# A change to a kernel

A Trainium2 kernel in Tile. Each change is traced through the code before it is run; then its result is given, and at the end why.

## The inputs

From the reference program:

~~~python
D_MODEL = 1024
BATCH = 1
SEQ = 512
DEPTH = 1
N_HEADS = 8
HEAD_DIM = 64
V_DIM = 2 * HEAD_DIM
QK_WIDTH = N_HEADS * 2 * HEAD_DIM
ATTN_WIDTH = N_HEADS * V_DIM
LRU_WIDTH = D_MODEL
LRU_BLOCKS = 8
LRU_BLOCK = LRU_WIDTH // LRU_BLOCKS
CONV_WIDTH = 4
LRU_C = 8.0
D_FF = 4 * D_MODEL
N_BUCKETS = 32
MAX_DISTANCE = 128
Q_BLOCK = 128
EPS = 1e-6
IN_WIDTH = 3 * QK_WIDTH // 2 * 0 + QK_WIDTH + QK_WIDTH + ATTN_WIDTH + 2 * LRU_WIDTH + 2 * D_MODEL
kernel_name = 'hybrid_diffattn_rglru_gated_block'
_drawn_inputs = setup_inputs
def setup_inputs(seed: int = 0) -> dict:
    key = jax.random.key(seed)
    ks = jax.random.split(key, 24)
    f32 = jnp.float32
    nrm = lambda k, shape, scale: jax.random.normal(k, shape, f32) * scale
    gain = lambda k, shape: 1.0 + 0.05 * jax.random.normal(k, shape, f32)
    x = jax.random.normal(ks[0], (BATCH, SEQ, D_MODEL), f32)
    u = jax.random.uniform(ks[15], (DEPTH, LRU_WIDTH), f32, minval=0.9, maxval=0.999)
    a0 = u ** (1.0 / LRU_C)
    lru_lambda = jnp.log(a0) - jnp.log1p(-a0)
    return {
        'x': x,
        'norm_mix_g': gain(ks[1], (DEPTH, D_MODEL)),
        'w_in': nrm(ks[2], (DEPTH, D_MODEL, IN_WIDTH), D_MODEL ** -0.5),
        'q_norm_g': gain(ks[3], (DEPTH, HEAD_DIM)),
        'k_norm_g': gain(ks[4], (DEPTH, HEAD_DIM)),
        'lambda_q1': nrm(ks[5], (DEPTH, HEAD_DIM), 0.1),
        'lambda_k1': nrm(ks[6], (DEPTH, HEAD_DIM), 0.1),
        'lambda_q2': nrm(ks[7], (DEPTH, HEAD_DIM), 0.1),
        'lambda_k2': nrm(ks[8], (DEPTH, HEAD_DIM), 0.1),
        'subln_g': gain(ks[9], (DEPTH, V_DIM)),
        'conv_w': nrm(ks[10], (DEPTH, CONV_WIDTH, LRU_WIDTH), CONV_WIDTH ** -0.5),
        'conv_b': nrm(ks[11], (DEPTH, LRU_WIDTH), 0.02),
        'w_rg_a': nrm(ks[12], (DEPTH, LRU_BLOCKS, LRU_BLOCK, LRU_BLOCK), LRU_BLOCK ** -0.5),
        'b_rg_a': nrm(ks[13], (DEPTH, LRU_BLOCKS, LRU_BLOCK), 0.02),
        'w_rg_x': nrm(ks[14], (DEPTH, LRU_BLOCKS, LRU_BLOCK, LRU_BLOCK), LRU_BLOCK ** -0.5),
        'b_rg_x': nrm(ks[16], (DEPTH, LRU_BLOCKS, LRU_BLOCK), 0.02),
        'lru_lambda': lru_lambda,
        'w_proj_attn': nrm(ks[17], (DEPTH, ATTN_WIDTH, D_MODEL), ATTN_WIDTH ** -0.5),
        'w_proj_rnn': nrm(ks[18], (DEPTH, LRU_WIDTH, D_MODEL), LRU_WIDTH ** -0.5),
        'w_out': nrm(ks[19], (DEPTH, D_MODEL, D_MODEL), D_MODEL ** -0.5),
        'norm_mlp_g': gain(ks[20], (DEPTH, D_MODEL)),
        'w_up': nrm(ks[21], (DEPTH, D_MODEL, D_FF), D_MODEL ** -0.5),
        'w_down': nrm(ks[22], (DEPTH, D_FF, D_MODEL), D_FF ** -0.5),
        'rel_bias': nrm(ks[23], (N_BUCKETS, N_HEADS), 0.5),
    }
def setup_inputs(seed=0):
    import zlib
    import numpy as np
    out = dict(_drawn_inputs(seed))
    spreads = {}
    factors = {'k_norm_g': 2.701, 'lambda_q1': 64.0, 'lambda_k2': 3.396, 'b_rg_a': 64.0, 'b_rg_x': 39.255}
    for name, (base, spread) in spreads.items():
        noise = np.random.default_rng([zlib.crc32(name.encode()), seed]).standard_normal(out[name].shape)
        drawn = base * np.exp(spread * noise) if base else spread * noise
        out[name] = __import__('jax').numpy.asarray(drawn.astype(out[name].dtype))
    for name, factor in factors.items():
        out[name] = (out[name] * factor).astype(out[name].dtype)
    return out
~~~

## The kernel

This version passes the check below. Lines that stand in the diff are not repeated here, as marked.

~~~python
import math
from contextlib import ExitStack
import numpy as np
import concourse.bass as bass
import concourse.tile as tile
from concourse import mybir
from concourse.masks import make_identity
from concourse._compat import with_exitstack
F32 = mybir.dt.float32
F32R = mybir.dt.float32r
I32 = mybir.dt.int32
AF = mybir.ActivationFunctionType
ALU = mybir.AluOpType
AX = mybir.AxisListType
P = 128
S = 512
DM = 1024
NT = S // P
KT = DM // P
NH = 8
DFF = 4096
EPS = 1e-6
LAMBDA_INIT = 0.8 - 0.6 * math.exp(0.0)
NBUCKET = 32
TW = 640
MASKED = -1e30
C_CW, C_CB, C_BA, C_BX, C_LM, C_QG, C_KG, C_SG = 0, 32, 40, 48, 56, 64, 65, 66
NSM = 67
@with_exitstack
def tile_block(ctx: ExitStack, tc: tile.TileContext, x, w_in, w_rga, w_rgx, w_pa, w_pr, w_o,
               w_up, w_dn, rel_bias, smalls, lamv, g_mix, g_mlp, onehot, out):
    nc = tc.nc
    cp = ctx.enter_context(tc.tile_pool(name="cp", bufs=1))
    dp = ctx.enter_context(tc.tile_pool(name="dp", bufs=1, space=bass.MemoryType.DRAM))
# ... lines 35 to 52 stand in the diff
        return wload(w[k0 * P:(k0 + 4) * P, c0:c0 + 256].rearrange("(k p) c -> p k c", p=P), 4, 256)
    def wrows(w, k0, c0):
        return wload(w[k0 * P:(k0 + 2) * P, c0:c0 + 512].rearrange("(k p) c -> p k c", p=P), 2, 512)
    def mm3(o, l, r, first, last):
        T.matmul(o, l[0], r[0], start=first, stop=False)
        T.matmul(o, l[0], r[1], start=False, stop=False)
        T.matmul(o, l[1], r[0], start=False, stop=last)
    def split(hi, lo, src, scale=None):
        if scale is None:
            A.copy(hi, src)
            V.tensor_tensor(out=lo, in0=src, in1=hi.bitcast(F32), op=ALU.subtract)
# ... lines 64 to 71 stand in the diff
                kk = 4 * u + k
                r = acts(kk)
# ... lines 74 to 80 stand in the diff
    G.memset(ones, 1.0)
    mhalf = cp.tile([P, 16], F32, name="mhalf")
    G.memset(mhalf, -0.5)
    def rstd_of(dst, ss, n, width):
        t = sm.tile([P, width], F32, tag="ms", name="ms")
# ... lines 86 to 98 stand in the diff
            d = [z[:, 4 * g:4 * g + 4, t * P:(t + 1) * P] for z in dst]
            split(d[0], d[1], pv)
    smt = cp.tile([P, NSM], F32, name="smt")
    with tc.tile_pool(name="p1", bufs=1) as p1:
        gb = p1.tile([P, DM], F32, name="gb")
        xs = []
        for t in range(NT):
            xt = p1.tile([P, DM], F32, tag="x", name="x", bufs=4)
            nc.sync.dma_start(xt, x[t * P:(t + 1) * P, :])
            xs.append(xt)
            if t == 0:
                G.dma_start(gb, g_mix.broadcast_to([P, DM]))
                G.dma_start(smt, smalls)
        for t in range(NT):
# ... lines 113 to 119 stand in the diff
        ts = slice(t * P, (t + 1) * P)
        return hT[0][:, k, ts], hT[1][:, k, ts]
    qg = cp.tile([P, 1], F32, name="qg")
    V.tensor_scalar(out=qg, in0=smt[:, C_QG:C_QG + 1], scalar1=0.125, scalar2=None, op0=ALU.mult)
    kg = smt[:, C_KG:C_KG + 1]
    sg = cp.tile([P, 1], F32, name="sg")
    V.tensor_scalar(out=sg, in0=smt[:, C_SG:C_SG + 1], scalar1=1.0 - LAMBDA_INIT, scalar2=None, op0=ALU.mult)
    hb = cp.tile([P, 16], F32, name="hb")
    V.tensor_scalar(out=hb, in0=smt[:, C_BA:C_BA + 16], scalar1=0.5, scalar2=None, op0=ALU.mult)
    lneg = cp.tile([P, 1], F32, name="lneg")
    sp = cp.tile([P, 3, KT], F32, name="sp")
    with tc.tile_pool(name="p2", bufs=1) as p2:
        lt = p2.tile([P, 2, 2, 64], F32, name="lt")
        G.dma_start(lt, lamv.rearrange("(o a b c) -> o a b c", o=1, a=2, b=2).broadcast_to([P, 2, 2, 64]))
        pr = p2.tile([P, 2, 64], F32, name="pr")
        V.tensor_tensor(out=pr, in0=lt[:, :, 0, :], in1=lt[:, :, 1, :], op=ALU.mult)
        ls = p2.tile([P, 2], F32, name="ls")
        V.tensor_reduce(out=ls, in_=pr, axis=AX.X, op=ALU.add)
        le = p2.tile([P, 2], F32, name="le")
        A.activation(le, ls, AF.Exp)
        V.scalar_tensor_tensor(out=lneg, in0=le[:, 1:2], scalar=-LAMBDA_INIT, in1=le[:, 0:1], op0=ALU.add, op1=ALU.subtract)
        lam = smt[:, C_LM:C_LM + KT]
        def t8(n):
            return p2.tile([P, KT], F32, name=n, tag=n)
        ab, e, den, s, s2, po, tmp, mx = (t8(n) for n in ("ab", "e", "den", "s", "s2", "po", "tmp", "mx"))
        A.activation(ab, lam, AF.Abs)
        A.activation(e, ab, AF.Exp, scale=-1.0)
        V.tensor_scalar(out=den, in0=e, scalar1=2.0, scalar2=None, op0=ALU.add)
        V.reciprocal(tmp, den)
        V.tensor_tensor(out=s, in0=e, in1=tmp, op=ALU.mult)
        V.tensor_tensor(out=s2, in0=s, in1=s, op=ALU.mult)
        V.memset(po, 1.0 / 17.0)
        for j in range(7, -1, -1):
            V.tensor_tensor(out=tmp, in0=po, in1=s2, op=ALU.mult)
            V.tensor_scalar(out=po, in0=tmp, scalar1=1.0 / (2 * j + 1), scalar2=None, op0=ALU.add)
        V.tensor_tensor(out=tmp, in0=po, in1=s, op=ALU.mult)
        V.tensor_scalar(out=mx, in0=lam, scalar1=-1.0, scalar2=0.0, op0=ALU.mult, op1=ALU.max)
        V.scalar_tensor_tensor(out=den, in0=tmp, scalar=2.0, in1=mx, op0=ALU.mult, op1=ALU.add)
        V.tensor_scalar(out=sp[:, 0, :], in0=den, scalar1=-4.0, scalar2=None, op0=ALU.mult)
        V.tensor_scalar(out=sp[:, 1, :], in0=den, scalar1=2.0, scalar2=None, op0=ALU.mult)
        oh = p2.tile([64, TW], F32, name="oh")
        G.dma_start(oh, onehot)
        rb = p2.tile([64, 32], F32, name="rb")
        G.memset(rb, 0.0)
        G.memset(rb[32:33, :], MASKED)
        G.dma_start(rb[0:NBUCKET, 0:NH], rel_bias)
        tb = p2.tile([32, TW], F32, name="tb")
        for c0, n in ((0, 512), (512, 128)):
            ps = psum("at")
            T.matmul(ps[:32, :n], rb, oh[:, c0:c0 + n], start=True, stop=True)
            V.tensor_copy(tb[:, c0:c0 + n], ps[:32, :n])
        tdram = dp.tile([NH, TW], F32, name="tdram")
        nc.sync.dma_start(tdram, tb[:NH, :])
        trep = dp.tile([NH, P * TW], F32, name="trep")
        nc.sync.dma_start(trep.rearrange("h (r y) -> h r y", r=P), tdram.rearrange("h (o y) -> h o y", o=1).broadcast_to([NH, P, TW]))
    rdram = dp.tile([NH, S], F32, name="rdram")
    es_act = ExitStack()
# ... lines 177 to 291 stand in the diff
            for a, (x0, y0) in enumerate(((0, 0), (0, 1), (1, 0))):
# ... lines 293 to 390 stand in the diff
    h2T = [fin.tile([P, KT, S], F32R, tag=f"h2T{j}", name=f"h2T{j}") for j in range(2)]
    x2, ss2 = [], []
    for t in range(NT):
        xt = fin.tile([P, DM], F32, tag="x2", name="x2", bufs=4)
# ... lines 395 to 404 stand in the diff
            mm3(ps[t], (mT[k][0][:, ts], mT[k][1][:, ts]), (u[0][:, k % 2, :], u[1][:, k % 2, :]), k == 0, k == KT - 1)
        if half == 0:
# ... lines 407 to 439 stand in the diff
                q = fin.tile([P, S], F32, tag="rsq", name="rsq", bufs=2)
                A.activation(q, r, AF.Square)
                f = 2 * j + c
                if f < 8:
                    u = fin.tile([P, 2, S], F32R, tag="up", name="up", bufs=11)
# ... lines 445 to 468 stand in the diff
    nf = np.maximum(n, 1).astype(np.float32)
    large = 16 + (np.log(nf / np.float32(16)) / np.float32(math.log(8.0)) * np.float32(16)).astype(np.int32)
    b = np.where(n < 16, n, np.minimum(large, NBUCKET - 1))
    oh = np.zeros((64, TW), np.float32)
    for y in range(TW):
        oh[b[y] if d[y] >= 0 else NBUCKET, y] = 1.0
    return oh
def kernel(**inputs):
    import concourse.bacc as _bacc
    from concourse.bass_utils import run_bass_kernel_spmd as _run
    g = {k: np.asarray(v) for k, v in inputs.items()}
    pt = lambda a: a.reshape(-1, KT, P).transpose(2, 0, 1).reshape(P, -1)
    smalls = np.concatenate([
        pt(g["conv_w"][0]), pt(g["conv_b"]), pt(g["b_rg_a"].reshape(1, DM)), pt(g["b_rg_x"].reshape(1, DM)), pt(g["lru_lambda"]),
        np.tile(g["q_norm_g"][0], 2).reshape(P, 1), np.tile(g["k_norm_g"][0], 2).reshape(P, 1), g["subln_g"][0].reshape(P, 1)], axis=1)
    lamv = np.concatenate([g["lambda_q1"][0], g["lambda_k1"][0], g["lambda_q2"][0], g["lambda_k2"][0]])
    ins = dict(x=g["x"][0], w_in=g["w_in"][0], w_rga=g["w_rg_a"][0], w_rgx=g["w_rg_x"][0], w_pa=g["w_proj_attn"][0],
               w_pr=g["w_proj_rnn"][0], w_o=g["w_out"][0], w_up=g["w_up"][0], w_dn=g["w_down"][0], rel_bias=g["rel_bias"],
               smalls=smalls, lamv=lamv, g_mix=g["norm_mix_g"], g_mlp=g["norm_mlp_g"], onehot=_onehot())
    nc = _bacc.Bacc("TRN2", target_bir_lowering=False, num_devices=1)
    arrays, args = {}, []
    for name, a in ins.items():
        a = np.ascontiguousarray(a)
        arrays[f"in_{name}_dram"] = a
        args.append(nc.dram_tensor(f"in_{name}_dram", a.shape, mybir.dt.from_np(a.dtype), kind="ExternalInput").ap())
    args.append(nc.dram_tensor("out_0_dram", (S, DM), F32, kind="ExternalOutput").ap())
    with tile.TileContext(nc) as tc:
        tile_block(tc, *args)
    r = _run(nc, [arrays], core_ids=[0])
    return r.results[0]["out_0_dram"].reshape(1, S, DM)
~~~

## The check

Each version is built for the chip and then run in the instruction-level simulator with its race detector on. The run must end, and the outputs must be finite and agree with the reference within bounds. A version can fail by a data race, a semaphore race, a deadlock, NaN or inf, wrong values, a read of memory that it has not written, or a refusal by the build. The simulator fills memory that was never written with NaN and refuses most reads of bytes that still belong to an earlier tile. Tile gives a tile its slot at its first write; tiles of one tag take their slots in the order in which the code first writes them, while other ready work may be reordered; a deadlock over slots is found when the kernel is built. The race detector takes semaphore waits and drains, with what follows from them, as order. Queue order serves between TensorE's matmuls and transposes, except in the row-tile case below; on another engine it does not order a compute instruction's write after an earlier compute instruction's read, whatever the distance. It also counts as data races, when nothing orders them, two engines on one PSUM bank and 32-partition quadrant, reads included; two matmuls from different row tiles of one tiling mode into one bank and quadrant; and two Pool instructions in which different Q7 cores both read or both write the same 16 partitions, the cores being counted from each operand's start partition. A wait on an engine's compute instruction covers its earlier compute instructions. Most reads of SBUF or PSUM bytes last written under another tensor's name are refused, padding included.

## Change 1, to the kernel above

~~~diff
--- before.py
+++ after.py
@@ -35,18 +35,23 @@
     wp = ctx.enter_context(tc.tile_pool(name="wp", bufs=3))
     hp = ctx.enter_context(tc.tile_pool(name="hp", bufs=1))
     sm = ctx.enter_context(tc.tile_pool(name="sm", bufs=4))
-    pp = ctx.enter_context(tc.tile_pool(name="pp", bufs=4, space=bass.MemoryType.PSUM))
+    es_ps = ExitStack()
+    def psum_pool(name):
+        es_ps.close()
+        return es_ps.enter_context(tc.tile_pool(name=name, bufs=1, space=bass.MemoryType.PSUM, reuse_waits="tile"))
+    pp = psum_pool("ppa")
+    nb = {"acc": 3, "at": 5}
     V, A, G, T = nc.vector, nc.scalar, nc.gpsimd, nc.tensor
     def psum(tag):
-        return pp.tile([P, 512], F32, tag=tag, name=tag)
+        return pp.tile([P, 512], F32, tag=tag, name=tag, bufs=nb[tag])
     WOFF = 400
     def wload(src, a, b):
         with tc.high_priority(offset=WOFF):
-            raw = wp.tile([P, a, b], F32, tag="wraw", name="wraw")
+            raw = wp.tile([P, a, b], F32, tag="wraw", name="wraw", bufs=2)
             nc.sync.dma_start(raw, src)
-            hi = wp.tile([P, a, b], F32R, tag="whi", name="whi")
+            hi = wp.tile([P, a, b], F32R, tag="whi", name="whi", bufs=4)
             A.copy(hi, raw)
-            lo = wp.tile([P, a, b], F32R, tag="wlo", name="wlo")
+            lo = wp.tile([P, a, b], F32R, tag="wlo", name="wlo", bufs=4)
             V.tensor_tensor(out=lo, in0=raw, in1=hi.bitcast(F32), op=ALU.subtract)
         return hi, lo
     def wcols(w, k0, c0):
@@ -64,8 +69,8 @@
         else:
             A.activation(hi, src, AF.Copy, scale=scale)
             V.scalar_tensor_tensor(out=lo, in0=src, scalar=scale, in1=hi.bitcast(F32), op0=ALU.mult, op1=ALU.subtract)
-    def cols_proj(w, c0, acts, tag="acc"):
-        ps = [psum(tag), psum(tag)]
+    def cols_proj(w, c0, acts, done):
+        ps = [psum("acc"), psum("acc")]
         for u in range(2):
             hi, lo = wcols(w, 4 * u, c0)
             for k in range(4):
@@ -74,7 +79,22 @@
                 for c in range(2):
                     cs = slice(c * P, (c + 1) * P)
                     mm3(ps[c], (hi[:, k, cs], lo[:, k, cs]), r, kk == 0, kk == KT - 1)
-        return ps
+                if kk == KT - 1:
+                    done(ps)
+                yield 1.3
+    def run(g):
+        for _ in g:
+            pass
+    def weave(main, filler):
+        for want in main:
+            while want > 0:
+                got = next(filler, None)
+                if got is None:
+                    break
+                want -= got
+    def chain(*gs):
+        for g in gs:
+            yield from g
     ident = cp.tile([P, P], F32, name="ident")
     make_identity(nc, ident)
     ones = cp.tile([P, 1], F32, name="ones")
@@ -86,13 +106,15 @@
         V.tensor_scalar(out=t, in0=ss, scalar1=1.0 / n, scalar2=EPS, op0=ALU.mult, op1=ALU.add)
         G.tensor_tensor(out=dst, in0=t, in1=mhalf[:, :width], op=ALU.pow)
     hT = [hp.tile([P, KT, S], F32R, tag=f"hT{j}", name=f"hT{j}") for j in range(2)]
-    def norm_T(xt, ss, gb, t, dst, pool):
+    def norm_a(xt, ss, gb, pool):
         rs = sm.tile([P, 1], F32, tag="rs1", name="rs1")
         rstd_of(rs, ss, DM, 1)
         xn = pool.tile([P, DM], F32, tag="xn", name="xn", bufs=2)
         V.scalar_tensor_tensor(out=xn, in0=xt, scalar=rs, in1=gb, op0=ALU.mult, op1=ALU.mult)
+        return xn
+    def norm_b(xn, t, dst, tag):
         for g in range(2):
-            ps = psum("at")
+            ps = psum(tag)
             for b in range(4):
                 T.transpose(out=ps[:, b * P:(b + 1) * P], in_=xn[:, (4 * g + b) * P:(4 * g + b + 1) * P], identity=ident)
             pv = ps.rearrange("p (b q) -> p b q", b=4)
@@ -113,7 +135,7 @@
             ss = sm.tile([P, 1], F32, tag="ss1", name="ss1")
             sq = p1.tile([P, DM], F32, tag="sq", name="sq")
             A.activation(sq, xs[t], AF.Square, accum_out=ss)
-            norm_T(xs[t], ss, gb, t, hT, p1)
+            norm_b(norm_a(xs[t], ss, gb, p1), t, hT, "at")
     def h_act(k):
         return hT[0][:, k, :], hT[1][:, k, :]
     def h_tok(k, t):
@@ -177,115 +199,77 @@
     actp = es_act.enter_context(tc.tile_pool(name="actp", bufs=16, side="right", reuse_waits="tile"))
     es_at = ExitStack()
     wk = es_at.enter_context(tc.tile_pool(name="wk", bufs=1, reuse_waits="tile"))
-    qp = wk
     toep = []
     for h in range(NH):
         th_ = wk.tile([P, S], F32, tag=f"toep{h}", name=f"toep{h}")
         t0 = trep[h:h + 1, :]
         G.dma_start(th_, bass.AP(tensor=t0.tensor, offset=t0.offset + 127, ap=[[TW - 1, P], [1, S]]))
         toep.append(th_)
+    PT = []
+    for half in range(2):
+        PT.append([wk.tile([P, 2 + 2 * half, 256], F32R, name=f"pt{half}{z}", tag=f"pt{half}{z}") for z in range(2)])
+        for z in range(2):
+            G.memset(PT[half][z][:, 1 + 2 * half, 0:P].bitcast(F32), 0.0)
     def unit(name, dt=F32R):
         return actp.tile([P, 2, S], dt, tag="unit", name=name)
-    R, aT = [None] * KT, [None] * NH
+    R, aT, mT = [None] * KT, [None] * NH, [None] * KT
+    tgr, tga = [None] * KT, [None] * KT
     OQ, OK_, OV, OX, OG, OGA, OGR = (j * DM for j in range(7))
-    def rnn_chunk(j, rp):
-        def w2(name, dt=F32, bufs=1):
-            return rp.tile([P, S], dt, tag=name, name=name, bufs=bufs)
-        graw = rp.tile([P, 2, 2, P], F32, tag="graw", name="graw")
-        for z, wsrc in enumerate((w_rga, w_rgx)):
-            nc.sync.dma_start(graw[:, z], wsrc[2 * j:2 * j + 2].rearrange("n e f -> e n f"))
-        gw = [rp.tile([P, 2, 2, P], F32R, tag=f"gw{z}", name=f"gw{z}") for z in range(2)]
-        split(gw[0], gw[1], graw)
-        px = cols_proj(w_in, OX + 256 * j, h_act)
-        pg = cols_proj(w_in, OG + 256 * j, h_act)
-        for c in range(2):
-            t = 2 * j + c
-            p = px[c]
-            xc = w2("xc", bufs=2)
-            cw = lambda tap: smt[:, C_CW + 8 * tap + t:C_CW + 8 * tap + t + 1]
-            A.activation(xc, p, AF.Identity, scale=cw(3), bias=smt[:, C_CB + t:C_CB + t + 1])
-            for tap in range(3):
-                sh = 3 - tap
-                V.scalar_tensor_tensor(out=xc[:, sh:], in0=p[:, :S - sh], scalar=cw(tap), in1=xc[:, sh:], op0=ALU.mult, op1=ALU.add)
-            xh, xl = w2("xh", F32R), w2("xl", F32R)
-            split(xh, xl, xc)
-            th = []
-            for z in range(2):
-                ps = psum("at")
-                mm3(ps, (gw[0][:, z, c, :], gw[1][:, z, c, :]), (xh, xl), True, True)
-                tt = w2(f"tt{z}", bufs=2)
-                A.activation(tt, ps, AF.Tanh, scale=0.5, bias=hb[:, 8 * z + t:8 * z + t + 1])
-                th.append(tt)
-            w, ti = th
-            ae = w2("ae")
-            A.activation(ae, w, AF.Exp, scale=sp[:, 0, t:t + 1], bias=sp[:, 0, t:t + 1])
-            A.activation(w, w, AF.Tanh, scale=sp[:, 1, t:t + 1], bias=sp[:, 1, t:t + 1])
-            V.scalar_tensor_tensor(out=w, in0=ae, scalar=1.0, in1=w, op0=ALU.add, op1=ALU.mult)
-            V.scalar_tensor_tensor(out=ae, in0=w, scalar=2.0, in1=w, op0=ALU.subtract, op1=ALU.mult)
-            A.activation(ae, ae, AF.Sqrt, scale=-0.25)
-            V.tensor_scalar(out=w, in0=w, scalar1=-1.0, scalar2=1.0, op0=ALU.mult, op1=ALU.add)
-            V.scalar_tensor_tensor(out=xc, in0=ti, scalar=1.0, in1=xc, op0=ALU.add, op1=ALU.mult)
-            V.tensor_tensor(out=xc, in0=xc, in1=ae, op=ALU.mult)
-            V.tensor_tensor_scan(out=ae, data0=w, data1=xc, initial=0.0, op0=ALU.mult, op1=ALU.add)
-            g = pg[c]
-            c1 = math.sqrt(2.0 / math.pi)
-            q = w2("q", bufs=2)
-            A.activation(q, g, AF.Square)
-            V.tensor_scalar(out=q, in0=q, scalar1=0.044715 * c1, scalar2=c1, op0=ALU.mult, op1=ALU.add)
-            V.tensor_tensor(out=q, in0=g, in1=q, op=ALU.mult)
-            A.activation(q, q, AF.Tanh)
-            V.scalar_tensor_tensor(out=q, in0=q, scalar=1.0, in1=g, op0=ALU.add, op1=ALU.mult)
-            V.scalar_tensor_tensor(out=q, in0=q, scalar=0.5, in1=ae, op0=ALU.mult, op1=ALU.mult)
-            R[t] = rp.tile([P, 2, S], F32R, tag="R", name="R", bufs=8)
-            split(R[t][:, 0, :], R[t][:, 1, :], q)
-    def qkv_pair(j):
-        def proj(o):
+    def qkv_pair(j, qk, v):
+        def proj(o, bank):
             ws = [wcols(w_in, 4 * u, o + 256 * j) for u in range(2)]
-            bank = [psum("acc") for _ in range(2)]
             for t in range(NT):
+                if t % 2 == 0:
+                    bank.append(psum("acc"))
                 b = bank[t // 2][:, 256 * (t % 2):256 * (t % 2) + 256]
                 for k in range(KT):
                     w = ws[k // 4]
                     mm3(b, h_tok(k, t), (w[0][:, k % 4, :], w[1][:, k % 4, :]), k == 0, k == KT - 1)
-            return bank
-        qk = {}
-        for qi, o, gsc in ((0, OQ, qg), (1, OK_, kg)):
-            bank = proj(o)
-            qn = []
-            for b in bank:
-                n = wk.tile([P, S], F32, tag="qn", name="qn", bufs=4)
-                nv = n.rearrange("p (g d) -> p g d", g=8)
-                A.activation(n, b, AF.Square)
-                ss = sm.tile([P, 8], F32, tag="ss8", name="ss8")
-                V.tensor_reduce(out=ss, in_=nv, axis=AX.X, op=ALU.add)
-                rs = sm.tile([P, 8], F32, tag="rs8", name="rs8")
-                rstd_of(rs, ss, 64, 8)
-                V.tensor_tensor(out=nv, in0=b.rearrange("p (g d) -> p g d", g=8),
-                                in1=rs.rearrange("p (g o) -> p g o", o=1).broadcast_to([P, 8, 64]), op=ALU.mult)
-                qn.append(n)
-            for hh in range(2):
-                ps = psum("at")
-                for t in range(NT):
-                    c0 = 256 * (t % 2) + P * hh
-                    T.transpose(out=ps[:, t * P:(t + 1) * P], in_=qn[t // 2][:, c0:c0 + P], identity=ident)
-                d = unit("qkT")
-                split(d[:, 0, :], d[:, 1, :], ps, gsc)
-                qk[hh, qi] = d
-        vb = proj(OV)
-        v = []
-        for t2 in range(2):
-            vt = wk.tile([P, 2, 2, 256], F32R, tag="v", name="v", bufs=3)
-            split(vt[:, 0], vt[:, 1], vb[t2].rearrange("p (t c) -> p t c", t=2))
-            v.append(vt)
-        return qk, v
-    def head(h, qk, v):
-        def w2(name, bufs=1):
-            return wk.tile([P, S], F32, tag=name, name=name, bufs=bufs)
-        hh = h % 2
-        T_h = toep[h]
-        qT, kT = qk[hh, 0], qk[hh, 1]
-        av = psum("at")
-        for i in range(NT):
+                yield 2.6
+        def normed(b, qn):
+            n = wk.tile([P, S], F32, tag="qn", name="qn", bufs=4)
+            nv = n.rearrange("p (g d) -> p g d", g=8)
+            A.activation(n, b, AF.Square)
+            ss = sm.tile([P, 8], F32, tag="ss8", name="ss8")
+            V.tensor_reduce(out=ss, in_=nv, axis=AX.X, op=ALU.add)
+            rs = sm.tile([P, 8], F32, tag="rs8", name="rs8")
+            rstd_of(rs, ss, 64, 8)
+            V.tensor_tensor(out=nv, in0=b.rearrange("p (g d) -> p g d", g=8),
+                            in1=rs.rearrange("p (g o) -> p g o", o=1).broadcast_to([P, 8, 64]), op=ALU.mult)
+            qn.append(n)
+        def turn(qi, qn, gsc, hh):
+            ps = psum("at")
+            for t in range(NT):
+                c0 = 256 * (t % 2) + P * hh
+                T.transpose(out=ps[:, t * P:(t + 1) * P], in_=qn[t // 2][:, c0:c0 + P], identity=ident)
+            d = unit("qkT")
+            split(d[:, 0, :], d[:, 1, :], ps, gsc)
+            qk[hh, qi] = d
+        banks = {o: [] for o in (OQ, OK_, OV)}
+        qn = {o: [] for o in (OQ, OK_)}
+        pend = []
+        for o, qi, gsc in ((OQ, 0, qg), (OK_, 1, kg), (OV, None, None)):
+            for t, cost in enumerate(proj(o, banks[o])):
+                if t % 2 == 1:
+                    b = banks[o][t // 2]
+                    if o != OV:
+                        normed(b, qn[o])
+                    else:
+                        vt = wk.tile([P, 2, 2, 256], F32R, tag="v", name="v", bufs=4)
+                        split(vt[:, 0], vt[:, 1], b.rearrange("p (t c) -> p t c", t=2))
+                        v.append(vt)
+                if pend and t >= 2:
+                    turn(*pend.pop(0))
+                    cost += 0.45
+                yield cost
+            if o != OV:
+                pend = [(qi, qn[o], gsc, 0), (qi, qn[o], gsc, 1)]
+    def attn_pair(j, qk, v, pad):
+        st = {}
+        todo = []
+        def logits(s):
+            hh, i = s // NT, s % NT
+            qT, kT = qk[hh, 0], qk[hh, 1]
             n = P * (i + 1)
             N = max(256, n)
             lg = [psum("at"), psum("at")]
@@ -293,98 +277,227 @@
                 for c in range(2):
                     r = slice(64 * c, 64 * c + 64)
                     T.matmul(lg[c][:, :N], qT[r, x0, i * P:(i + 1) * P], kT[r, y0, :N], start=a == 0, stop=a == 2)
+            st[s] = lg
+        def soft_a(s):
+            hh, i = s // NT, s % NT
+            n = P * (i + 1)
+            lg = st[s]
             mx = sm.tile([P, 2], F32, tag="mx", name="mx")
-            pe = [w2("pe", 4), w2("pe", 4)]
-            for c in range(2):
-                V.tensor_tensor_reduce(out=pe[c][:, :n], in0=lg[c][:, :n], in1=T_h[:, 384 - P * i:512], scale=1.0, scalar=-3e38,
-                                       op0=ALU.add, op1=ALU.max, accum_out=mx[:, c:c + 1])
+            pe = [wk.tile([P, S], F32, tag="pe", name="pe", bufs=5) for _ in range(2)]
+            for c in range(2):
+                V.tensor_tensor_reduce(out=pe[c][:, :n], in0=lg[c][:, :n], in1=toep[2 * j + hh][:, 384 - P * i:512], scale=1.0,
+                                       scalar=-3e38, op0=ALU.add, op1=ALU.max, accum_out=mx[:, c:c + 1])
             nm = sm.tile([P, 2], F32, tag="nm", name="nm")
             V.tensor_scalar(out=nm, in0=mx, scalar1=-1.0, scalar2=None, op0=ALU.mult)
             sums = sm.tile([P, 2], F32, tag="sums", name="sums")
             for c in range(2):
                 A.activation(pe[c][:, :n], pe[c][:, :n], AF.Exp, bias=nm[:, c:c + 1], accum_out=sums[:, c:c + 1])
+            st[s] = pe, sums
+        def soft_b(s):
+            n = P * (s % NT + 1)
+            pe, sums = st[s]
             rc = sm.tile([P, 2], F32, tag="rc", name="rc")
             V.reciprocal(rc, sums)
             r2 = sm.tile([P, 1], F32, tag="r2", name="r2")
             V.tensor_scalar(out=r2, in0=rc[:, 1:2], scalar1=lneg, scalar2=None, op0=ALU.mult)
             V.tensor_scalar(out=pe[0][:, :n], in0=pe[0][:, :n], scalar1=rc[:, 0:1], scalar2=None, op0=ALU.mult)
             V.scalar_tensor_tensor(out=pe[0][:, :n], in0=pe[1][:, :n], scalar=r2, in1=pe[0][:, :n], op0=ALU.mult, op1=ALU.add)
+            st[s] = pe[0]
+        def turn(s):
+            i = s % NT
             tp = psum("at")
             for b in range(i + 1):
-                T.transpose(out=tp[:, b * P:(b + 1) * P], in_=pe[0][:, b * P:(b + 1) * P], identity=ident)
-            tv = tp[:, :n].rearrange("p (b q) -> p b q", b=i + 1)
+                T.transpose(out=tp[:, b * P:(b + 1) * P], in_=st[s][:, b * P:(b + 1) * P], identity=ident)
+            tv = tp[:, :P * (i + 1)].rearrange("p (b q) -> p b q", b=i + 1)
             half, qs = i // 2, slice((i % 2) * P, (i % 2) * P + P)
             pt = PT[half]
             split(pt[0][:, :i + 1, qs], pt[1][:, :i + 1, qs], tv)
+        def av(s):
+            hh, i = s // NT, s % NT
+            half = i // 2
+            pt = PT[half]
+            if half == 0:
+                st["av", hh] = psum("at")
+            o = st["av", hh]
+            for k in range(i + 1):
+                vt = v[k // 2]
+                mm3(o[:, 256 * half:256 * half + 256], (vt[:, 0, k % 2, P * hh:P * hh + P], vt[:, 1, k % 2, P * hh:P * hh + P]),
+                    (pt[0][:, k, :], pt[1][:, k, :]), k == 0, k == i)
+        def post_a(hh):
+            o = st["av", hh]
+            of = wk.tile([P, S], F32, tag="of", name="of", bufs=2)
+            sq = wk.tile([P, S], F32, tag="osq", name="osq")
+            A.copy(of, o)
+            A.activation(sq, o, AF.Square)
+            st["of", hh] = of, sq
+        def post_b(hh):
+            of, sq = st["of", hh]
+            ps = psum("at")
+            for t in range(NT):
+                T.matmul(ps[:, t:t + 1], sq[:, t * P:(t + 1) * P], ones, start=True, stop=True)
+            rs = sm.tile([P, NT], F32, tag="rs4", name="rs4")
+            rstd_of(rs, ps[:, :NT], P, NT)
+            G.dma_start(rdram[2 * j + hh, :].rearrange("(t p) -> p t", p=P), rs)
+        def post_c(hh):
+            rb_ = wk.tile([P, S], F32, tag="osq", name="rb")
+            G.dma_start(rb_, rdram[2 * j + hh:2 * j + hh + 1, :].broadcast_to([P, S]))
+            st["rb", hh] = rb_
+        def post_d(hh):
+            of = st["of", hh][0]
+            V.tensor_tensor(out=of, in0=of, in1=st["rb", hh], op=ALU.mult)
+            h = 2 * j + hh
+            aT[h] = unit("aT")
+            split(aT[h][:, 0, :], aT[h][:, 1, :], of, sg)
+        acts = {}
+        def at(step, f, *a):
+            acts.setdefault(step, []).append((f, a))
+        for s in range(2 * NT):
+            hh, i = s // NT, s % NT
+            at(s, logits, s)
+            at(s, soft_a, s)
+            at(s + 1, soft_b, s)
+            at(s + 2, turn, s)
             if i % 2 == 1:
-                for k in range(i + 1):
-                    vt = v[k // 2]
-                    mm3(av[:, 256 * half:256 * half + 256], (vt[:, 0, k % 2, P * hh:P * hh + P], vt[:, 1, k % 2, P * hh:P * hh + P]),
-                        (pt[0][:, k, :], pt[1][:, k, :]), k == 0, k == i)
-        of, sq = w2("of"), w2("osq")
-        A.copy(of, av)
-        A.activation(sq, av, AF.Square)
-        ps = psum("at")
-        for t in range(NT):
-            T.matmul(ps[:, t:t + 1], sq[:, t * P:(t + 1) * P], ones, start=True, stop=True)
-        rs = sm.tile([P, NT], F32, tag="rs4", name="rs4")
-        rstd_of(rs, ps[:, :NT], P, NT)
-        G.dma_start(rdram[h, :].rearrange("(t p) -> p t", p=P), rs)
-        rb_ = w2("rb")
-        G.dma_start(rb_, rdram[h:h + 1, :].broadcast_to([P, S]))
-        V.tensor_tensor(out=of, in0=of, in1=rb_, op=ALU.mult)
-        aT[h] = unit("aT")
-        split(aT[h][:, 0, :], aT[h][:, 1, :], of, sg)
-    trp = [None] * KT
-    tga = [None] * KT
-    def gate(dst, j, off):
-        ps = cols_proj(w_in, off + 256 * j, h_act)
-        u = unit("gate", F32)
-        for c in range(2):
-            A.activation(u[:, c, :], ps[c], AF.Tanh, scale=0.5)
-            dst[2 * j + c] = u[:, c, :]
-    mT = [None] * KT
-    def y_attn(j):
-        ps = cols_proj(w_pa, 256 * j, lambda k: (aT[k][:, 0, :], aT[k][:, 1, :]))
-        for c in range(2):
-            d = tga[2 * j + c]
-            V.scalar_tensor_tensor(out=d, in0=d, scalar=1.0, in1=ps[c], op0=ALU.add, op1=ALU.mult)
-    def y_rnn(j, mh):
-        ps = cols_proj(w_pr, 256 * j, lambda k: (R[k][:, 0, :], R[k][:, 1, :]))
-        for c in range(2):
-            t = 2 * j + c
-            m = trp[t]
-            V.scalar_tensor_tensor(out=m, in0=m, scalar=1.0, in1=ps[c], op0=ALU.add, op1=ALU.mult)
-            V.tensor_tensor(out=m, in0=m, in1=tga[t], op=ALU.add)
-            mT[t] = mh[0][:, t, :], mh[1][:, t, :]
-            split(mT[t][0], mT[t][1], m, 0.5)
-    PT = []
-    for half in range(2):
-        PT.append([wk.tile([P, 2 + 2 * half, 256], F32R, name=f"pt{half}{z}", tag=f"pt{half}{z}") for z in range(2)])
-        for z in range(2):
-            G.memset(PT[half][z][:, 1 + 2 * half, 0:P].bitcast(F32), 0.0)
-    qkv = qkv_pair(0)
+                at(s + 3, av, s)
+            if i == 3:
+                at(s + 3, post_a, hh)
+                at(s + 4, post_b, hh)
+                at(s + 5, post_c, hh)
+                at(s + 6, post_d, hh)
+        order = [post_d, post_c, post_b, av, post_a, turn, logits, soft_a, soft_b]
+        for step in sorted(acts):
+            for f, a in sorted(acts[step], key=lambda z: order.index(z[0])):
+                f(*a)
+            yield pad
+    def rnn_chunk(j, rp):
+        def w2(name, dt=F32, bufs=2):
+            return rp.tile([P, S], dt, tag=name, name=name, bufs=bufs)
+        graw = rp.tile([P, 2, 2, P], F32, tag="graw", name="graw")
+        for z, wsrc in enumerate((w_rga, w_rgx)):
+            nc.sync.dma_start(graw[:, z], wsrc[2 * j:2 * j + 2].rearrange("n e f -> e n f"))
+        gw = [rp.tile([P, 2, 2, P], F32R, tag=f"gw{z}", name=f"gw{z}") for z in range(2)]
+        c1 = math.sqrt(2.0 / math.pi)
+        d = [dict() for _ in range(2)]
+        def conv(px):
+            split(gw[0], gw[1], graw)
+            for c in range(2):
+                t, p = 2 * j + c, px[c]
+                cw = lambda tap: smt[:, C_CW + 8 * tap + t:C_CW + 8 * tap + t + 1]
+                xc = d[c]["xc"] = w2("xc")
+                A.activation(xc, p, AF.Identity, scale=cw(3), bias=smt[:, C_CB + t:C_CB + t + 1])
+                for tap in range(3):
+                    sh = 3 - tap
+                    V.scalar_tensor_tensor(out=xc[:, sh:], in0=p[:, :S - sh], scalar=cw(tap), in1=xc[:, sh:], op0=ALU.mult, op1=ALU.add)
+                d[c]["x2"] = w2("xh", F32R), w2("xl", F32R)
+                split(*d[c]["x2"], xc)
+        def gelu_a(pg):
+            for c in range(2):
+                q = d[c]["q"] = w2("q")
+                d[c]["g"] = pg[c]
+                A.activation(q, pg[c], AF.Square)
+            for c in range(2):
+                q = d[c]["q"]
+                V.tensor_scalar(out=q, in0=q, scalar1=0.044715 * c1, scalar2=c1, op0=ALU.mult, op1=ALU.add)
+                V.tensor_tensor(out=q, in0=d[c]["g"], in1=q, op=ALU.mult)
+        def gates():
+            for c in range(2):
+                t = 2 * j + c
+                th = []
+                for z in range(2):
+                    ps = psum("at")
+                    mm3(ps, (gw[0][:, z, c, :], gw[1][:, z, c, :]), d[c]["x2"], True, True)
+                    tt = w2(f"tt{z}")
+                    A.activation(tt, ps, AF.Tanh, scale=0.5, bias=hb[:, 8 * z + t:8 * z + t + 1])
+                    th.append(tt)
+                d[c]["th"] = th
+                ae = d[c]["ae"] = w2("ae")
+                A.activation(ae, th[0], AF.Exp, scale=sp[:, 0, t:t + 1], bias=sp[:, 0, t:t + 1])
+                A.activation(th[0], th[0], AF.Tanh, scale=sp[:, 1, t:t + 1], bias=sp[:, 1, t:t + 1])
+        def gelu_b():
+            for c in range(2):
+                q = d[c]["q"]
+                A.activation(q, q, AF.Tanh)
+                V.scalar_tensor_tensor(out=q, in0=q, scalar=1.0, in1=d[c]["g"], op0=ALU.add, op1=ALU.mult)
+        def lru():
+            for c in range(2):
+                (w, ti), ae, xc = d[c]["th"], d[c]["ae"], d[c]["xc"]
+                V.scalar_tensor_tensor(out=w, in0=ae, scalar=1.0, in1=w, op0=ALU.add, op1=ALU.mult)
+                V.scalar_tensor_tensor(out=ae, in0=w, scalar=2.0, in1=w, op0=ALU.subtract, op1=ALU.mult)
+                V.tensor_scalar(out=w, in0=w, scalar1=-1.0, scalar2=1.0, op0=ALU.mult, op1=ALU.add)
+                V.scalar_tensor_tensor(out=xc, in0=ti, scalar=1.0, in1=xc, op0=ALU.add, op1=ALU.mult)
+            for c in range(2):
+                A.activation(d[c]["ae"], d[c]["ae"], AF.Sqrt, scale=-0.25)
+        def scan():
+            for c in range(2):
+                (w, ti), ae, xc, q = d[c]["th"], d[c]["ae"], d[c]["xc"], d[c]["q"]
+                V.tensor_tensor(out=xc, in0=xc, in1=ae, op=ALU.mult)
+                V.tensor_tensor_scan(out=ae, data0=w, data1=xc, initial=0.0, op0=ALU.mult, op1=ALU.add)
+                V.scalar_tensor_tensor(out=q, in0=q, scalar=0.5, in1=ae, op0=ALU.mult, op1=ALU.mult)
+                t = 2 * j + c
+                R[t] = rp.tile([P, 2, S], F32R, tag="R", name="R", bufs=8)
+                split(R[t][:, 0, :], R[t][:, 1, :], q)
+        yield from cols_proj(w_in, OX + 256 * j, h_act, conv)
+        yield from cols_proj(w_in, OG + 256 * j, h_act, gelu_a)
+        gates()
+        gelu_b()
+        yield 2.6
+        lru()
+        yield 0
+        scan()
+        yield 0
+    def gate(dst, off):
+        for j in range(4):
+            def done(ps, j=j):
+                u = unit("gate", F32)
+                for c in range(2):
+                    A.activation(u[:, c, :], ps[c], AF.Tanh, scale=0.5)
+                    dst[2 * j + c] = u[:, c, :]
+            yield from cols_proj(w_in, off + 256 * j, h_act, done)
+    def y_attn():
+        for j in range(4):
+            def done(ps, j=j):
+                for c in range(2):
+                    d = tga[2 * j + c]
+                    V.scalar_tensor_tensor(out=d, in0=d, scalar=1.0, in1=ps[c], op0=ALU.add, op1=ALU.mult)
+            yield from cols_proj(w_pa, 256 * j, lambda k: (aT[k][:, 0, :], aT[k][:, 1, :]), done)
+    def y_rnn(mh):
+        for j in range(4):
+            def done(ps, j=j):
+                for c in range(2):
+                    t = 2 * j + c
+                    m = tgr[t]
+                    V.scalar_tensor_tensor(out=m, in0=m, scalar=1.0, in1=ps[c], op0=ALU.add, op1=ALU.mult)
+                    V.tensor_tensor(out=m, in0=m, in1=tga[t], op=ALU.add)
+                    mT[t] = mh[0][:, t, :], mh[1][:, t, :]
+                    split(mT[t][0], mT[t][1], m, 0.5)
+            yield from cols_proj(w_pr, 256 * j, lambda k: (R[k][:, 0, :], R[k][:, 1, :]), done)
+    qk, v = {}, []
+    run(qkv_pair(0, qk, v))
+    ga = gate(tga, OGA)
     for j in range(4):
-        head(2 * j, *qkv)
-        head(2 * j + 1, *qkv)
+        nqk, nv = {}, []
         if j < 3:
-            qkv = qkv_pair(j + 1)
+            fill = qkv_pair(j + 1, nqk, nv)
+            weave(attn_pair(j, qk, v, 2.6), fill)
+            run(fill)
+        else:
+            weave(attn_pair(j, qk, v, 2.6), ga)
+        qk, v = nqk, nv
     es_at.close()
-    es_rp = ExitStack()
-    rp = es_rp.enter_context(tc.tile_pool(name="rp", bufs=1, reuse_waits="tile"))
-    for j in range(4):
-        rnn_chunk(j, rp)
-    for j in range(4):
-        gate(tga, j, OGA)
-    for j in range(4):
-        y_attn(j)
-    for j in range(4):
-        gate(trp, j, OGR)
-    mh = [hp.tile([P, KT, S], F32R, tag=f"hT{j}", name=f"mT{j}") for j in range(2)]
-    for j in range(4):
-        y_rnn(j, mh)
-    es_rp.close()
+    pp = psum_pool("ppb")
+    nb = {"acc": 5, "at": 3}
+    with tc.tile_pool(name="rp", bufs=1, reuse_waits="tile") as rp:
+        fill = chain(ga, y_attn())
+        for j in range(4):
+            for cost in rnn_chunk(j, rp):
+                weave(iter([1.0 if cost else 5.2]), fill)
+        run(fill)
+        run(gate(tgr, OGR))
+        mh = [hp.tile([P, KT, S], F32R, tag=f"hT{j}", name=f"mT{j}") for j in range(2)]
+        run(y_rnn(mh))
     es_act.close()
+    pp = psum_pool("ppc")
+    nb = {"acc": 8}
     fin = ctx.enter_context(tc.tile_pool(name="fin", bufs=1, reuse_waits="tile"))
     gb2 = fin.tile([P, DM], F32, name="gb2")
     nc.sync.dma_start(gb2, g_mlp.broadcast_to([P, DM]))
@@ -395,10 +508,25 @@
         nc.sync.dma_start(xt, x[t * P:(t + 1) * P, :])
         x2.append(xt)
         ss2.append(sm.tile([P, 2], F32, tag="ss2", name="ss2"))
+    def add_x2(ps, t, half):
+        cs = slice(512 * half, 512 * half + 512)
+        V.tensor_tensor(out=x2[t][:, cs], in0=ps, in1=x2[t][:, cs], op=ALU.add)
+        sq = fin.tile([P, S], F32, tag="relu", name="sq2", bufs=2)
+        A.activation(sq, x2[t][:, cs], AF.Square, accum_out=ss2[t][:, half:half + 1])
+    def norm2_a(t):
+        s1 = sm.tile([P, 1], F32, tag="ss1", name="ssx")
+        V.tensor_tensor(out=s1, in0=ss2[t][:, 0:1], in1=ss2[t][:, 1:2], op=ALU.add)
+        return norm_a(x2[t], s1, gb2, fin)
+    def up_mm(ps, us, ts):
+        for c in range(2):
+            cs = slice(c * P, (c + 1) * P)
+            for k in range(KT):
+                u = us[k // 4]
+                mm3(ps[c][:, ts], (u[0][:, k % 4, cs], u[1][:, k % 4, cs]), (h2T[0][:, k, ts], h2T[1][:, k, ts]), k == 0, k == KT - 1)
+    xn2 = [None] * NT
     for half in range(2):
-        cs = slice(512 * half, 512 * half + 512)
+        us = [wrows(w_o, 2 * u, 512 * half) for u in range(4)]
         ps = [psum("acc") for _ in range(NT)]
-        us = [wrows(w_o, 2 * u, 512 * half) for u in range(4)]
         def mm(t, k):
             u = us[k // 2]
             ts = slice(t * P, (t + 1) * P)
@@ -407,33 +535,27 @@
             for k in range(KT):
                 for t in range(NT):
                     mm(t, k)
-        for t in range(NT):
-            if half == 1:
+            for t in range(NT):
+                add_x2(ps[t], t, 0)
+        else:
+            for t in range(NT):
                 for k in range(KT):
                     mm(t, k)
-            V.tensor_tensor(out=x2[t][:, cs], in0=ps[t], in1=x2[t][:, cs], op=ALU.add)
-            sq = fin.tile([P, S], F32, tag="m", name="sq2", bufs=2)
-            A.activation(sq, x2[t][:, cs], AF.Square, accum_out=ss2[t][:, half:half + 1])
-            if half == 1:
-                s1 = sm.tile([P, 1], F32, tag="ss1", name="ssx")
-                V.tensor_tensor(out=s1, in0=ss2[t][:, 0:1], in1=ss2[t][:, 1:2], op=ALU.add)
-                norm_T(x2[t], s1, gb2, t, h2T, fin)
+                add_x2(ps[t], t, 1)
+                xn2[t] = norm2_a(t)
+                if t > 0:
+                    norm_b(xn2[t - 1], t - 1, h2T, "acc")
+    early = []
+    for j in range(1):
+        us = [wcols(w_up, 4 * u, 256 * j) for u in range(2)]
+        ps = [psum("acc"), psum("acc")]
+        up_mm(ps, us, slice(0, 256))
+        early.append((ps, us))
+        if j == 0:
+            norm_b(xn2[3], 3, h2T, "acc")
     for ch in range(2):
         up = []
-        for j in range(8):
-            f0 = 2048 * ch + 256 * j
-            if ch == 0 and j < 2:
-                ps = [psum("acc"), psum("acc")]
-                us = [wcols(w_up, 4 * u, f0) for u in range(2)]
-                for hf in range(2):
-                    ts = slice(256 * hf, 256 * hf + 256)
-                    for c in range(2):
-                        cs = slice(c * P, (c + 1) * P)
-                        for k in range(KT):
-                            u = us[k // 4]
-                            mm3(ps[c][:, ts], (u[0][:, k % 4, cs], u[1][:, k % 4, cs]), (h2T[0][:, k, ts], h2T[1][:, k, ts]), k == 0, k == KT - 1)
-            else:
-                ps = cols_proj(w_up, f0, lambda k: (h2T[0][:, k, :], h2T[1][:, k, :]))
+        def relu2(ps, j):
             for c in range(2):
                 r = fin.tile([P, S], F32, tag="relu", name="relu", bufs=2)
                 A.activation(r, ps[c], AF.Relu)
@@ -445,24 +567,39 @@
                     u = u[:, 0, :], u[:, 1, :]
                 else:
                     if f == 8:
-                        uh = [hp.tile([P, KT, S], F32R, tag=f"hT{z}", name=f"upT{z}") for z in range(2)]
+                        uh[:] = [hp.tile([P, KT, S], F32R, tag=f"hT{z}", name=f"upT{z}") for z in range(2)]
                     u = uh[0][:, f - 8, :], uh[1][:, f - 8, :]
                 split(u[0], u[1], q)
                 up.append(u)
+        uh = []
+        for j in range(8):
+            if ch == 0 and j < 1:
+                ps, us = early[j]
+                up_mm(ps, us, slice(256, 512))
+                relu2(ps, j)
+            else:
+                run(cols_proj(w_up, 2048 * ch + 256 * j, lambda k: (h2T[0][:, k, :], h2T[1][:, k, :]), lambda ps: relu2(ps, j)))
         for half in range(2):
             cs = slice(512 * half, 512 * half + 512)
-            ps = [psum("at") for _ in range(NT)]
+            us = []
+            ps = [psum("acc") for _ in range(NT)]
+            def mm(f, t):
+                hi, lo = us[f // 2]
+                ts = slice(t * P, (t + 1) * P)
+                mm3(ps[t], (up[f][0][:, ts], up[f][1][:, ts]), (hi[:, f % 2, :], lo[:, f % 2, :]), f == 0, f == 15)
             for u in range(8):
-                hi, lo = wrows(w_dn, 16 * ch + 2 * u, 512 * half)
-                for k in range(2):
-                    f = 2 * u + k
-                    for t in range(NT):
-                        ts = slice(t * P, (t + 1) * P)
-                        mm3(ps[t], (up[f][0][:, ts], up[f][1][:, ts]), (hi[:, k, :], lo[:, k, :]), f == 0, f == 15)
+                us.append(wrows(w_dn, 16 * ch + 2 * u, 512 * half))
+                if u < 6:
+                    for f in (2 * u, 2 * u + 1):
+                        for t in range(NT):
+                            mm(f, t)
             for t in range(NT):
+                for f in range(12, 16):
+                    mm(f, t)
                 V.tensor_tensor(out=x2[t][:, cs], in0=ps[t], in1=x2[t][:, cs], op=ALU.add)
                 if ch == 1:
                     nc.sync.dma_start(out[t * P:(t + 1) * P, cs], x2[t][:, cs])
+    es_ps.close()
 def _onehot():
     d = 511 - np.arange(TW)
     n = np.maximum(d, 0)
~~~

### Trace

1. The hunks, in order.
 - Pools: `pp` becomes successive one-buffer PSUM pools made by `psum_pool`, with `nb` giving acc 3 + at 5. Weight tags become wraw 2, whi 4 and wlo 4.
 - `cols_proj` becomes a generator with a `done` callback; `run`, `weave` and `chain` are added.
 - `norm_T` splits into `norm_a` and `norm_b`.
 - `wk` tiles: PT moves up, v takes 4, pe 5, of 2, and rb shares tag osq.
 - `qkv_pair` and `attn_pair` become generators. `rnn_chunk` is staged; gates and projections become generators.
 - Phases change to ppb (acc 5, at 3) and ppc (acc 8).
 - The tail adds `early`, `up_mm`, `relu2`, and a down projection that holds its last weights.

2. PSUM capacity. A [P,512] F32 tile is 2048 B, one bank. 3+5, 5+3 and 8 each make 8 banks. `psum` reads `pp` and `nb` from the enclosing function when called, so rebinding takes effect. In ppc no call uses "at": `norm_b` passes "acc" and the down projection now uses "acc". No KeyError results.

3. SBUF during attention, where growth is largest. wk: toep 8×2048=16384; PT (2+4)×1024×2=12288; qn 8192; v 4×4096=16384; pe 5×2048=10240; of 4096; osq 2048; total 69632. actp is 16×4096=65536, hT 32768, wp 8192+16384+16384=40960. These give 208896. cp adds about 1152 (ident 512, smt 288, the rest small). sm, about twelve tags of four 32-byte slots, adds about 1536. The total is 211584 against about 212,800 (about 208 KiB), so it fits with about 1.2 KB left. The rnn phase replaces wk by about 66 KiB, which is smaller.

4. Do the qkv buffers recycle? OQ takes banks at t=0 and 2; `normed` reads each at t=1 and 3. OK_ takes its first while the last OQ bank is being read, so three acc slots serve. OQ's transposes pop at t=2 and t=3 of OK_, OK_'s at the same places of OV. The qn tiles are four in all, and the next pair starts after both sets have been read.

5. Attention slots. Step s runs `logits(s)` and `soft_a(s)`, then `soft_b` at s+1, `turn` at s+2, and av at s+3 for odd i. At step 4: av(1), turn(2), logits(4). At step 5: turn(3), logits(5). At step 6: av(3), `post_a(0)`, turn(4). With av holding one of five banks, at worst a logits tile waits for `post_a`, which needs only turn(3), earlier work. No ring forms. pe: at step s+2, turn(s) comes before `soft_a(s+2)`, so four tiles are live in five.

6. PT reuse: turn(4) overwrites PT[0] at step 6, while av(1) read it at step 4. turn(6) writes PT[1] at step 8, after av(3) at step 6. The zero blocks at `[:, 1 + 2 * half, 0:P]` stay untouched, since i=0 writes block 0 only and i=2 writes blocks 0 to 2. The values match the old code.

7. Does osq sharing cross? For hh=0: sq at step 6, read by `post_b` at 7, rb written at 8, read at 9. For hh=1 the next sq comes at step 10. One slot suffices, and each user writes the whole tile under its own name.

8. av halves share one bank: the second group's start clears bits of the bank but not data, per the Trainium skill's PSUM page, and the first group has ended. The same holds for `up_mm` on columns 0:256 and later 256:512.

9. Units: during pair 3, four qkT, eight aT and four gate make at most 16. Later eight aT, four tga and four tgr make 16. Closed.

10. Does `ga` cross the pool change? attn_pair(3) has steps 0 to 13, each yielding 2.6; `ga` yields 1.3, so 28 yields are drawn of 32. Three column groups finish; the fourth has run kk=0..3. Its two acc tiles are from ppa, and `pp = psum_pool("ppb")` closes ppa before kk=4..7 and the Tanh read.

11. What would order those? Tile's release of a tile depends on all its accessors and is generated after tracing, and the new pools use `reuse_waits="tile"`. The first px tile of ppb on such a bank then waits for the late Tanh. Could that be a cycle? The remaining `ga` work needs h_act, one whi pair beside the one rnn holds (four slots), and a gate unit; none needs px. Its matmuls are ready and may be scheduled before the waiting px matmul. No cycle is seen. How the builder treats a tile touched after its pool closes is not printed, so this stays the risk.

12. rnn phase: live acc at a trace point is px or pg (2) plus one filler pair (2), within five. px is finished in `conv` before pg's callback; pg is last read in `gelu_b`. The "at" gates use one bank at a time from three. gw recycles after `gates`, graw after the split in `conv`. tga is written before `y_attn`, since `chain` runs `ga` first, and all aT exist by then.

13. Tail: the half-1 `us` holds four whi/wlo, exactly the slots; the early weights wait for those matmuls, none of which need the early tiles. `up_mm` on 0:256 reads h2T of t=0,1, written by `norm_b` at t=1 and t=2. `norm_b(3)` precedes the 256:512 pass. acc in ppc: at worst early 2 plus pairs of norm banks, within eight. In the down projection, weights u=6 and u=7 are held for the last loop, two of four slots. `uh[:]` is filled at f == 8, before `uh[0]` is read; the j lambda runs at once.

14. Operands: `G.tensor_tensor` in `rstd_of` still takes the PSUM-free tile t; `V.tensor_scalar` reads the PSUM sums. No Pool instruction touches PSUM.

15. Weighing: every slot count closes. The riskiest access is the fourth `ga` group's matmuls in ppa's banks after closure, held by the release that depends on all accessors. The forecast is a pass, with that crossing as the main doubt.

Verdict before the run: it passes the check (chance of passing: 62 in 100).

### Result

The version passed the check.

## Why change 1 passed

A near version deadlocked:

~~~text
DeadlockException: Deadlock detected!
Tile whi_5267 (needed by I-5268, InstTensorCopy from kernel.py::53) is waiting for a slot of tag 'whi' (without tag= or offset=, a tile's tag is its name) of pool 'wp' (bufs=3); all of that tag's slots are held by whi_5249, whi_5255, whi_5261.
Tile wraw_5597 (needed by I-5598, InstDMACopy from kernel.py::51) is waiting for a slot of tag 'wraw' (without tag= or offset=, a tile's tag is its name) of pool 'wp' (bufs=3); all of that tag's slots are held by wraw_5265, wraw_5457, wraw_5463.
If the tiles on a line above must be live at the same time, raise bufs= for their tag or give some of them another tag.
[cut]
~~~

From that version to this one:

~~~diff
--- before.py
+++ after.py
@@ -48,9 +48,9 @@
     def wload(src, a, b):
         with tc.high_priority(offset=WOFF):
-            raw = wp.tile([P, a, b], F32, tag="wraw", name="wraw")
+            raw = wp.tile([P, a, b], F32, tag="wraw", name="wraw", bufs=2)
             nc.sync.dma_start(raw, src)
-            hi = wp.tile([P, a, b], F32R, tag="whi", name="whi")
+            hi = wp.tile([P, a, b], F32R, tag="whi", name="whi", bufs=4)
             A.copy(hi, raw)
-            lo = wp.tile([P, a, b], F32R, tag="wlo", name="wlo")
+            lo = wp.tile([P, a, b], F32R, tag="wlo", name="wlo", bufs=4)
             V.tensor_tensor(out=lo, in0=raw, in1=hi.bitcast(F32), op=ALU.subtract)
         return hi, lo
@@ -284,5 +284,5 @@
             lg = st[s]
             mx = sm.tile([P, 2], F32, tag="mx", name="mx")
-            pe = [wk.tile([P, S], F32, tag="pe", name="pe", bufs=6) for _ in range(2)]
+            pe = [wk.tile([P, S], F32, tag="pe", name="pe", bufs=5) for _ in range(2)]
             for c in range(2):
                 V.tensor_tensor_reduce(out=pe[c][:, :n], in0=lg[c][:, :n], in1=toep[2 * j + hh][:, 384 - P * i:512], scale=1.0,
@@ -340,5 +340,5 @@
             G.dma_start(rdram[2 * j + hh, :].rearrange("(t p) -> p t", p=P), rs)
         def post_c(hh):
-            rb_ = wk.tile([P, S], F32, tag="rb", name="rb")
+            rb_ = wk.tile([P, S], F32, tag="osq", name="rb")
             G.dma_start(rb_, rdram[2 * j + hh:2 * j + hh + 1, :].broadcast_to([P, S]))
             st["rb", hh] = rb_
~~~

The tightest place is half 1 of the `w_o` projection. `us = [wrows(w_o, 2 * u, 512 * half) for u in range(4)]` loads four weight pairs, and each `t` then runs all eight `k`, so `us[0]` is still needed at `t` = 3 while `us[3]` is needed at `t` = 0. The line that keeps this right is `tag="whi", name="whi", bufs=4`, with `wlo` alike.

The near version had three slots. Its message shows `whi_5267` waiting on `whi_5249`, `whi_5255` and `whi_5261`. Each `wload` makes three tiles and three instructions, so the step of 6 means four consecutive loads. From the `ps` tiles of half 1 to the `early` loads the code makes 186 tiles and instructions (4 `ps` tiles, 96 matmuls, 12 for `add_x2`, 32 for `norm2_a`, 42 for three `norm_b`), which are 5271 to 5456. So `wraw_5457` and `wraw_5463` are the `early` weights, and half 1 is the place.

Ready matmuls cannot run ahead out of this. By the stated Tile rule, tiles of one tag are first written in code order. The "acc" banks of `norm_b(xn2[0], ...)` come before `ps[2]` and `ps[3]`. That `norm_b` needs `add_x2` at `t` = 0, hence `us[3]`; freeing `us[0]` needs `ps[3]`. With four slots the ring has no waiting edge. The `wraw` line follows from it: `wraw_5265` feeds the blocked copy.

The fourth slots cost 8192 bytes; `wraw`, `pe` and the shared "osq" return 4096, 2048 and 2048.

On a chip. No chip run of this version is shown, and a pass in the simulator leaves that open.

The trace in hindsight. The forecast was right. Step 13 decided it: "four whi/wlo, exactly the slots". It names the place and the count, though not the ring through `norm_b`'s "acc" banks that makes a smaller count fatal. Its bank count there, "early 2 plus pairs of norm banks", leaves out half 1's `ps` tiles, and the order of first writes was not worked through.

That bank count is, as a worst case, too small in what it names. The byte total of 211584 in step 3 recounts, as do the 28 of 32 yields in step 10.

The result settles the doubt of steps 10 and 11: finishing the fourth `ga` group in its ppa banks after that pool closes is accepted by build and simulator. Step 11 had left this to unseen builder behaviour. The result also confirms that five `pe` tiles and one "osq" slot, steps 5 and 7, are enough here.

To carry over. When a loop is turned so that each output tile consumes every weight tile, count the weight tiles held at once against `bufs`, and follow the first-write order of the PSUM tag to see whether later outputs can run early and free one.
